# A change to a kernel

A Trainium2 kernel in raw Bass. Each change is traced through the code before it is run; then its result is given, and at the end why.

## The inputs

From the reference program:

~~~python
D_MODEL = 1024
BATCH = 1
SEQ = 512
DEPTH = 2
GRID_W = 64
CHUNK = 128
Q_BLOCK = 128
N_HEADS = 8
N_KV_HEADS = 2
HEAD_DIM = 64
GQA_GROUP = N_HEADS // N_KV_HEADS
ATTN_WIDTH = N_HEADS * HEAD_DIM
KV_WIDTH = N_KV_HEADS * HEAD_DIM
SG_HEADS = 8
SG_HEAD_DIM = 64
SG_WIDTH = SG_HEADS * SG_HEAD_DIM
MIX_WIDTH = ATTN_WIDTH + SG_WIDTH
IN_WIDTH = ATTN_WIDTH + 2 * KV_WIDTH + 2 * SG_WIDTH
D_FF = 2816
CONV_W = 3
ROPE_THETA = 10000.0
EPS = 1e-6
MIX_WIDTH_2 = D_MODEL
ATTN_HEAD_DIM = 64
ATTN_WIDTH_2 = MIX_WIDTH_2 // 4
ATTN_HEADS = ATTN_WIDTH_2 // ATTN_HEAD_DIM
DILATED_PATTERNS = ((128, 1), (512, 4), (2048, 16))
CONV_CH = MIX_WIDTH_2 // 4
CONV_WIDTH = 31
GDN_HEAD_DIM = 128
GDN_WIDTH = MIX_WIDTH_2 - ATTN_WIDTH_2 - CONV_CH
GDN_HEADS = GDN_WIDTH // GDN_HEAD_DIM
GDN_CONV_WIDTH = 4
GDN_CHUNK = 64
FFN_HIDDEN = ((8 * D_MODEL + 3 * 256 - 1) // (3 * 256)) * 256
IN_WIDTH_2 = sum(IN_SPLIT_SIZES)
RMS_EPS = 1e-6
LN_EPS = 1e-5
L2_EPS = 1e-6
def setup_inputs(seed=0):
    out = dict(first_inputs(seed))
    for name, value in second_inputs(seed + 1).items():
        if name != "x":
            out[name + "_2"] = value
    return out
def setup_inputs(seed=0):
    import zlib
    import numpy as np
    out = dict(_drawn_inputs(seed))
    spreads = {}
    factors = {}
    for name, (base, spread) in spreads.items():
        noise = np.random.default_rng([zlib.crc32(name.encode()), seed]).standard_normal(out[name].shape)
        drawn = base * np.exp(spread * noise) if base else spread * noise
        out[name] = jnp.asarray(drawn.astype(out[name].dtype))
    for name, factor in factors.items():
        out[name] = (out[name] * factor).astype(out[name].dtype)
    return out
~~~

## The kernel

This version passes the check below. Parts that the changes do not touch are left out, as marked.

~~~python
import math
from contextlib import ExitStack
import concourse.bass as bass
from concourse import mybir
P = 128
F32 = mybir.dt.float32
F32R = mybir.dt.float32r
BF16 = mybir.dt.bfloat16
ALU = mybir.AluOpType
ACT = mybir.ActivationFunctionType
AX = mybir.AxisListType.X
ds = bass.ds
class Signal:
    def __init__(self, sem, per=1, base=0):
        self.sem, self.per, self.base = sem, per, base
    def at(self, layer, i):
        return layer * self.per + (i + (self.base + 1))
class Order:
    def __init__(self, eng, sem, begun):
        self.eng, self.sem, self.n, self.last, self.begun = eng, sem, 0, None, begun
# ... lines 21 to 24 left out
    def told(self, ins, signal, layer, i):
        ins.then_inc(signal.sem, 1)
        self.last = (signal.sem, signal.at(layer, i))
# ... lines 28 to 30 left out
    def wait_alone(self, sem, value, own=None):
# ... lines 32 to 42 left out
def network(nc, D, out, stop=None):
    SEQ, DM = D["x"].shape[1:]
    DEPTH = D["w_in"].shape[0]
    KD = DM // P
    TB = SEQ // P
# ... lines 48 to 60 left out
    NF = FF // P
# ... lines 62 to 64 left out
    PAIRS_IN, PAIRS_O, PAIRS_UP, PAIRS_DOWN = N_IN // 2, KD // 2, HALF, KD // 2
# ... lines 66 to 72 left out
    GT = D["gdn_short_conv_2"].shape[1]
# ... lines 74 to 77 left out
    NC, NA, NG = CC // P, AH // 2, 3 * GH
# ... lines 79 to 83 left out
    OFF_UP2 = [OFF_O2 + PAIRS_O + hf * (PAIRS_UP + PAIRS_DOWN) for hf in range(2)]
    OFF_DOWN2 = [o + PAIRS_UP for o in OFF_UP2]
    PAIRS2 = OFF_DOWN2[1] + PAIRS_DOWN
    BASE2 = DEPTH * PAIRS1
    PAIRS = BASE2 + DEPTH * PAIRS2
    D_DW, D_BIAS = 0, CT * NC
    D_LNG, D_LNB = D_BIAS + NC, D_BIAS + 2 * NC
    D_SC = D_BIAS + 3 * NC
    D_ON = D_SC + GT * NG
    N_PD = D_ON + 1
    with ExitStack() as ctx:
        def sb(name, shape, dt=F32, on=ctx):
            return on.enter_context(nc.sbuf_tensor(name, shape, dt))
        def sem(name, per=1):
            return Signal(ctx.enter_context(nc.semaphore(name)), per)
        def again(signal, per):
            return Signal(signal.sem, per, DEPTH * signal.per)
        ps = ctx.enter_context(nc.psum_tensor("ps", [P, 8, SEQ], F32))
        ACC, STAT, ROT, TRN = (0, 1), (2, 3), (4, 5), (6, 7)
        x = sb("x_sb", [P, KD, SEQ])
        h_hi, h_lo = sb("h_hi", [P, KD, SEQ], F32R), sb("h_lo", [P, KD, SEQ], F32R)
# ... lines 105 to 108 left out
        ssq = sb("ssq", [P, SEQ])
        sqt = sb("sqt", [P, 2, SEQ])
        lnt = sb("lnt", [P, SEQ])
        ident = sb("ident", [P, P])
        ones = sb("ones", [P, P])
        blk = sb("blk", [P, P])
        negones = sb("negones", [P, P], F32R)
        eps = sb("eps", [P, 2])
        GENS = 4 * DEPTH + 1
        gains = sb("gains", [P, GENS * KD + 2 * DEPTH * KD])
        pa = sb("pa", [P, DEPTH, 14])
        pb = sb("pb", [P, DEPTH, 2 * 2 * NF])
        pc = sb("pc", [P, DEPTH, 2 * 2 * NF])
# ... lines 122 to 132 stand in the diff
        w_loaded = [sem(f"w_loaded{s}") for s in range(2)]
        w_hi_ready = sem("w_hi_ready")
        w_lo_ready = sem("w_lo_ready")
        unit_done = sem("unit_done")
        acc_free = sem("acc_free")
        sq_ready, ssq_done = sem("sq_ready", KD), sem("ssq_done", KD)
        hhi_ready, h_ready = sem("hhi_ready", KD), sem("h_ready", KD)
# ... lines 140 to 209 left out
        def gain(i):
            return gains[:, i:i + 1] if isinstance(i, int) else gains[:, ds(i, 1)]
# ... lines 212 to 214 left out
        with ExitStack() as on:
            xs = sb("xs", [P, TB, DM], on=on)
            rows = sb("rows", [P, 9, P], on=on)
        N_GAINS = GENS * KD + 2 * DEPTH * KD
        ROWS = [N_GAINS] + [14, 4 * NF, 4 * NF, N_PD] * DEPTH
        COLS = [gains[:]] + [t[:, l, :] for l in range(DEPTH) for t in (pa, pb, pc, pd)]
        N_ROWS = len(ROWS)
        with ExitStack() as on:
# ... lines 223 to 243 left out
            rope = sb("rope", [P, 2, SEQ], on=on)
            perm = sb("perm", [P, P], on=on)
# ... lines 246 to 290 left out
        lt, p1, mrs2, msq2 = eg, dm, kb, sqt
# ... lines 292 to 294 left out
        state = ypad[:, 1, 0:GH * P].rearrange("p (h d) -> p h d", d=P)
        states = (state, *(t.rearrange("p (h d) -> p h d", d=P) for t in (mrs2[:, 1, :], eg[:, 0, :])))
        decayed = mrs2[:, 0, :].rearrange("p (h d) -> p h d", d=P)
        og = xT
# ... lines 299 to 308 stand in the diff
                        g = (b * DEPTH + l) * 2 + i
                        yield rows[g * KD:(g + 1) * KD, 0, :], by_rows(D[name][l])
# ... lines 311 to 316 stand in the diff
                        yield rows[i:i + 1, a, r * HD:(r + 1) * HD], D[name][l:l + 1, :]
                yield rows[2:2 + NS, a, :], by_rows(D["sg_norm_g"][l].rearrange("h d -> (h d)"))
                yield rows[2 + NS:2 + NS + NQ, a, :], by_rows(D["attn_out_g"][l])
                yield rows[2 + NS + NQ:2 + 2 * NS + NQ, a, :], by_rows(D["sg_out_g"][l])
                yield rows[0:2 * NF, a + 1, :], by_rows(D["conv_w"][l, 0])
                yield rows[2 * NF:4 * NF, a + 1, :], by_rows(D["conv_w"][l, 1])
                yield rows[0:2 * NF, a + 2, :], by_rows(D["conv_w"][l, 2])
                yield rows[2 * NF:4 * NF, a + 2, :], by_rows(D["conv_b"][l])
                yield rows[D_DW:D_BIAS, a + 3, :], by_rows(D["conv_dw_2"][l].rearrange("t c -> (t c)"))
                for at, name in ((D_BIAS, "conv_dw_bias_2"), (D_LNG, "conv_norm_gain_2"), (D_LNB, "conv_norm_bias_2")):
                    yield rows[at:at + NC, a + 3, :], by_rows(D[name][l])
                yield rows[D_SC:D_ON, a + 3, :], by_rows(D["gdn_short_conv_2"][l].rearrange("t c -> (t c)"))
# ... lines 329 to 335 stand in the diff
            return wv[name][ds(layer, 1), :, k0:k0 + kt, ds(col, P)].rearrange("l p k n -> p (l k) n")
        def plan1(layer):
            yield 0, 1, KD, lambda j, s: weight("w_in", layer, 0, KD, j * 2 * P + (NQ + 1 - s) * P)
            for at, tile0 in ((1, 0), (1 + NQ // 2, NQ + 2 + NS), (1 + NQ // 2 + NS // 2, NQ + 2)):
                yield at, 2, KD, lambda j, s, t=tile0: weight("w_in", layer, 0, KD, j * 2 * P + (t + s) * P)
            yield OFF_O, PAIRS_O, KD, lambda j, s: weight("w_o", layer, 0, KD, j * 2 * P + s * P)
            for hf in range(2):
                yield OFF_UP[hf], PAIRS_UP, KD, lambda j, s, hf=hf: weight(
                    "w_up", layer, 0, KD, j * P + (s * NF + hf * HALF) * P)
                yield OFF_DOWN[hf], PAIRS_DOWN, HALF, lambda j, s, hf=hf: weight(
                    "w_down", layer, hf * HALF, HALF, j * 2 * P + s * P)
        mixed = [t[:, i, :] for t, n in ((ya, NA), (yc, NC), (og, GH)) for i in range(n)]
        def plan2(layer):
            yield 0, NA, KD, lambda j, s: weight("w_in_2", layer, 0, KD, j * 2 * P + s * P)
            yield NA, NC, KD, lambda j, s: weight("w_in_2", layer, 0, KD, j * 2 * P + (3 * NA + s) * P)
            yield NA + NC, NA // 2, KD, lambda j, s: weight("w_in_2", layer, 0, KD, j * 2 * P + (2 * NA + s) * P)
            rest = NA + NC + NA // 2
            yield rest, PAIRS_IN2 - rest, KD, lambda j, s: weight("w_in_2", layer, 0, KD, j * 2 * P + (2 * rest + s) * P)
            yield OFF_O2, PAIRS_O, KD, lambda j, s: weight("w_out_2", layer, 0, KD, j * 2 * P + s * P)
            for hf in range(2):
                yield OFF_UP2[hf], PAIRS_UP, KD, lambda j, s, hf=hf: weight(
                    ("w_gate_2", "w_up_2")[s], layer, 0, KD, j * P + hf * HALF * P)
                yield OFF_DOWN2[hf], PAIRS_DOWN, HALF, lambda j, s, hf=hf: weight(
                    "w_down_2", layer, hf * HALF, HALF, j * 2 * P + s * P)
        block = ctx.enter_context(nc.Block())
        @block.sync
        def _(sp):
            def load(v, s, kt, src):
# ... lines 364 to 379 stand in the diff
                        with sp.Fori(j0, j1) as j:
                            for s in range(2):
                                load(BASE2 + L * PAIRS2 + off + j, s, kt, src(j, s))
                    if off == 0:
                        pairs(0, n)
                        sp.wait_ge(consts_made.sem, 1)
                        sp.wait_ge(rstd_ready.sem, rstd_ready.at(L * 2 + 2 * DEPTH, 0))
                        sp.dma_start(wab[:], D["w_in_2"].rearrange("l (k p) n -> l p k n", p=P)[ds(L, 1), :, :, N_IN2 * P:N_IN2 * P + 2 * GH]
# ... lines 388 to 393 left out
            for n0, n1 in STORES:
                sp.wait_ge(out_kept.sem, n1)
                sp.dma_start(out[0].rearrange("(t p) d -> p t d", p=P)[:, :, n0 * P:n1 * P],
                             xs[:, :, n0 * P:n1 * P]).then_inc(out_stored.sem, 16)
            sp.wait_ge(out_stored.sem, len(STORES) * 16)
            for s in range(2):
# ... lines 400 to 405 stand in the diff
            pool.dma_start(lev[:], D["c_lev"].rearrange("a p n -> p a n")).then_inc(c2_cast.sem, 16)
            pool.dma_start(rope2[:], D["c_rope2"].rearrange("a p n -> p a n")).then_inc(c2_loaded.sem, 16)
            pool.dma_start(perm2[:], D["c_perm2"]).then_inc(c2_loaded.sem, 16)
            pool.dma_start(tri[:], D["c_tri"]).then_inc(c2_loaded.sem, 16)
            def post_low(p, i):
# ... lines 411 to 413 left out
                nc.gpsimd.tensor_tensor(h_lo[:, n, :], pad[i % 2][:, 0:SEQ], h_hi[:, n, :].bitcast(F32),
                                        ALU.subtract).then_inc(plo_pool.sem, 1)
            def post_square_sum(p, n):
# ... lines 417 to 419 left out
                nc.gpsimd.tensor_tensor(ssq[:], sqt[:, 0, :] if n == 1 else ssq[:], sqt[:, n % 2, :], ALU.add)\
# ... lines 421 to 430 left out
            for L in range(DEPTH):
# ... lines 432 to 460 left out
        def _(pe):
            pe.sem_inc(unit_done.sem, 2)
            def unit(v, s, kt, rhs_hi, rhs_lo, wait_rhs):
# ... lines 464 to 466 left out
                pe.wait_ge(acc_free.sem, v * 2 + (s + 1))
# ... lines 468 to 471 left out
                pe.wait_ge(w_lo_ready.sem, v * 2 + (s + 3))
# ... lines 473 to 478 left out
            def first_pair(v, rhs_hi, rhs_lo, wait_rhs, early, late, before, early_low=False):
                def product(k, s, w, r, start=False, stop=False):
                    return pe.matmul(ps[:, ACC[s], :], w[s][:, k, :], r[:, k, :], start=start, stop=stop)
                def high(k, s):
                    product(k, s, whi, rhs_hi, start=k == early[0])
                    product(k, s, whi, rhs_lo)
                pe.wait_ge(w_hi_ready.sem, v * 2 + 1)
                pe.wait_ge(w_lo_ready.sem, v * 2 + 3)
                pe.wait_ge(acc_free.sem, v * 2 + 1)
                for k in early:
                    wait_rhs(k, 0)
                    high(k, 0)
                    product(k, 0, wlo, rhs_hi)
                pe.wait_ge(w_hi_ready.sem, v * 2 + 2)
                pe.wait_ge(acc_free.sem, v * 2 + 2)
                for k in early:
                    high(k, 1)
                low_left = [*early, *late]
                if early_low:
                    pe.wait_ge(w_lo_ready.sem, v * 2 + 4)
                    for k in early:
                        product(k, 1, wlo, rhs_hi)
                    low_left = late
                for k in late:
                    if k == before[0]:
                        before[1]()
                    wait_rhs(k, 0)
                    high(k, 0)
                    mm = product(k, 0, wlo, rhs_hi, stop=k == late[-1])
                    if k == late[-1]:
                        mm.then_inc(unit_done.sem, 1)
                    high(k, 1)
                pe.wait_ge(w_lo_ready.sem, v * 2 + 4)
                for k in low_left:
                    mm = product(k, 1, wlo, rhs_hi, stop=k == low_left[-1])
                mm.then_inc(unit_done.sem, 1)
# ... lines 515 to 531 stand in the diff
                            mm = product(k, s, wlo, rhs_hi, stop=s == 0 and k == KD - 1)
                        if s == 0 and k == KD - 1:
                            mm.then_inc(unit_done.sem, 1)
                for k in range(KD - 3, KD):
                    mm = product(k, 1, wlo, rhs_hi, stop=k == KD - 1)
                mm.then_inc(unit_done.sem, 1)
            def post_norm_sum(p):
                pe.wait_ge(pssq_done.sem, pssq_done.at(p, KD - 4))
                pe.matmul(ps[:, STAT[0], :], ones[:], ssq[:], start=True, stop=False)
                pe.wait_ge(psq_ready.sem, psq_ready.at(p, KD - 2))
                pe.matmul(ps[:, STAT[0], :], ones[:], sqt[:, 0, :], start=False, stop=False)
                pe.wait_ge(psq_ready.sem, psq_ready.at(p, KD - 1))
                pe.matmul(ps[:, STAT[0], :], ones[:], sqt[:, 1, :], start=False, stop=True).then_inc(stat_ready.sem, 1)
            def need_post(p):
                def wait(k, s):
                    if s == 0 and k in LOW_DVE:
                        pe.wait_ge(plo_dve.sem, plo_dve.at(p, LOW_DVE.index(k)))
                    elif s == 0:
                        pe.wait_ge(plo_pool.sem, plo_pool.at(p, LOW_POOL.index(k)))
                return wait
            def need_h(gen):
                def wait(k, s):
# ... lines 554 to 576 stand in the diff
                        pe.wait_ge(rstd_ready.sem, rstd_ready.at(L * 2, 0))
                    if i >= 2:
                        pe.wait_ge(qkrs_ready.sem, qkrs_ready.at(L, i - 2))
                    pe.matmul(ps[:, STAT[i % 2], :], blk[:], msq[:, i % 2, :], start=True, stop=True).then_inc(qkstat_ready.sem, 1)
                def partners(i):
# ... lines 582 to 584 left out
                    pe.matmul(ps[:, ROT[i % 2], :], perm[:], zk[:] if i == 0 else zq[:, i - 1, :],
                              start=True, stop=True).then_inc(rot_ready.sem, 1)
                def gated_sums(t):
# ... lines 588 to 592 left out
                    pe.matmul(ps[:, STAT[t % 2], :], blk[:], msq[:, t % 2, :], start=True, stop=True).then_inc(vvstat_ready.sem, 1)
                def turn_spatial():
                    pe.wait_ge(sgw_loaded.sem, L * 16 + 16)
                    for b in range(2):
                        for i in range(4):
                            mm = pe.transpose(ps[:, TRN[b], i * P:(i + 1) * P], sgw[:, 4 * b + i, :], ident[:])
                        mm.then_inc(wT_ready.sem, 1)
                def turn_values():
                    pe.wait_ge(acc_free.sem, V * 2 + 3)
                    pe.wait_ge(wT_kept.sem, wT_kept.at(L, 0))
                    for kt in range(TB):
                        mm = pe.transpose(ps[:, TRN[0], kt * P:(kt + 1) * P], zv[:, kt * P:(kt + 1) * P], ident[:])
# ... lines 605 to 616 left out
                def mix(t):
# ... lines 618 to 620 left out
                    if t < 2:
                        pe.wait_ge(acc_free.sem, V * 2 + N_IN + 2)
# ... lines 623 to 715 left out
                first_pair(V + OFF_O, a_hi, a_lo, need_merged, range(NQ, NQ + NS), range(NQ), (0, lambda: mixer_sum(NS + 3)),
                           early_low=True)
                with pe.Fori(1, PAIRS_O) as j:
                    for s in range(2):
                        unit(V + OFF_O + j, s, KD, a_hi, a_lo, need_merged)
                first_pair(V + OFF_UP[0], h_hi, h_lo, need_h(L * 2 + 1), range(KD - 2), range(KD - 2, KD),
                           (KD - 1, lambda: norm_sum(L * 2 + 1)))
                for hf in range(2):
                    with pe.Fori(1 - hf, PAIRS_UP) as j:
                        for s in range(2):
                            unit(V + OFF_UP[hf] + j, s, KD, h_hi, h_lo, need_h(L * 2 + 1))
# ... lines 727 to 729 left out
                    first_pair(V + OFF_DOWN[hf], a_hi, a_lo, need_a, range(HALF - 1), [HALF - 1], (None, None))
                    with pe.Fori(1, PAIRS_DOWN) as j:
                        for s in range(2):
                            unit(V + OFF_DOWN[hf] + j, s, HALF, a_hi, a_lo, need_a)
            for L in range(DEPTH):
                V = BASE2 + L * PAIRS2
                G = L * 2 + 2 * DEPTH
                need_in = need_h(G) if L == 0 else need_post(2 * L - 1)
# ... lines 738 to 744 stand in the diff
                    for k in range(KD):
                        for n, (w, r) in enumerate(((wab_hi, h_hi), (wab_lo, h_hi), (wab_hi, h_lo))):
                            mm = pe.matmul(ps[0:2 * GH, TRN[0], :], w[:, k, :], r[:, k, :],
                                           start=(k == 0 and n == 0), stop=(k == KD - 1 and n == 2))
                    mm.then_inc(ab_ready.sem, 1)
                def turn_gates():
                    pe.wait_ge(ab_kept.sem, ab_kept.at(L, 0))
                    for tb in range(TB):
                        mm = pe.transpose(ps[:, TRN[1], tb * P:(tb + 1) * P], probs2[:, 0, tb * P:(tb + 1) * P], ident[:])
                    mm.then_inc(abT_ready.sem, 1)
                def partners(i):
                    pe.wait_ge(acc_free.sem, V * 2 + i + 3)
# ... lines 757 to 760 left out
                    pe.matmul(ps[:, ROT[i % 2], :], perm2[:], za[:, i, :], start=True, stop=True).then_inc(rot2_ready.sem, 1)
                def turn_values():
                    pe.wait_ge(acc_free.sem, V * 2 + 3 * NA + 2 * NC + 2)
                    pe.wait_ge(ab_kept.sem, ab_kept.at(L, 0))
                    pe.wait_ge(gate_in.sem, gate_in.at(L, 0))
                    for i in range(NA):
                        for kt in range(TB):
                            mm = pe.transpose(ps[:, TRN[i], kt * P:(kt + 1) * P], za[:, 2 * NA + i, kt * P:(kt + 1) * P], ident[:])
                        mm.then_inc(v2T_ready.sem, 1)
                def scores(h, b):
# ... lines 771 to 776 left out
                    for i in range(2):
                        qb = 2 * b + i
                        pe.matmul(ps[:, STAT[i], :], qkr2[r:r + 64, t, qb * P:(qb + 1) * P], qkr2[r:r + 64, NA + t, :],
# ... lines 780 to 805 left out
                def l2_sums(i):
# ... lines 807 to 809 left out
                    pe.matmul(ps[:, (STAT + ROT)[i % 4], :], ones[:], l2s[:, i % 4, :], start=True, stop=True).then_inc(l2stat.sem, 1)
                def decay_sums():
# ... lines 812 to 816 left out
                    pe.matmul(ps[:, TRN[0], NCOL:2 * NCOL], ones[:], gflat, start=True, stop=True).then_inc(G_ready.sem, 1)
# ... lines 818 to 844 left out
                pe.wait_ge(acc_free.sem, V * 2 + N_IN2 + 2)
# ... lines 846 to 963 left out
                for c in range(NCH):
                    at = slice(c * CH, (c + 1) * CH)
                    pe.wait_ge(state_ready.sem, state_ready.at(L, c))
                    for h in range(GH):
                        mm = pe.matmul(ps[:, ROT[c % 2], h * P:(h + 1) * P], wTf[:, h, at], states[c % 3][:, h, :],
# ... lines 969 to 972 left out
                    if c < NCH - 1:
                        pe.wait_ge(vn_ready.sem, vn_ready.at(L, c))
                        for h in range(GH):
                            mm = pe.matmul(ps[:, TRN[c % 2], h * P:(h + 1) * P], kout[:, h, c, :], vns[c % 2][:, h, :],
# ... lines 977 to 981 left out
                for h in range(GH):
# ... lines 983 to 985 left out
                    pe.matmul(ps[:, STAT[h % 2], :], ones[:], msq2[:, h % 2, :], start=True, stop=True).then_inc(ogstat.sem, 1)
# ... lines 987 to 989 left out
                def post_sum(i):
                    pe.wait_ge(yssq_done.sem, yssq_done.at(L, i * (KD - 1) + KD - 2))
                    pe.matmul(ps[:, STAT[1], :], ones[:], prod[:], start=True, stop=False)
                    pe.wait_ge(ysq_ready.sem, ysq_ready.at(L, i * KD + KD - 1))
                    pe.matmul(ps[:, STAT[1], :], ones[:], cv[1][:], start=False, stop=True).then_inc(ystat_ready.sem, 1)
                with pe.Fori(0, PAIRS_O) as j:
# ... lines 996 to 1002 stand in the diff
                            unit(V + OFF_UP2[hf] + j, s, KD, h_hi, h_lo, need_post(2 * L))
                    def need_a2(k, s, hf=hf):
                        if s == 0:
                            pe.wait_ge(a2_ready.sem, a2_ready.at(L, hf * HALF + k))
                    first_pair(V + OFF_DOWN2[hf], a_hi, a_lo, need_a2, range(HALF - 1), [HALF - 1], (None, None))
                    with pe.Fori(1, PAIRS_DOWN) as j:
# ... lines 1009 to 1011 left out
            for n in range(KD):
                pe.wait_ge(x2_ready.sem, x2_ready.at(DEPTH - 1, KD + n))
                if n >= 2:
                    pe.wait_ge(out_kept.sem, n - 1)
                for tb in range(TB):
                    mm = pe.transpose(ps[:, ACC[n % 2], tb * P:(tb + 1) * P], x[:, n, tb * P:(tb + 1) * P], ident[:])
                mm.then_inc(out_turned.sem, 1)
# ... lines 1019 to 1028 stand in the diff
                act.activation(whi[s][:, 0:kt, :], raw[s][:, 0:kt, :], ACT.Copy).then_inc(w_hi_ready.sem, 1)
            def rs(dst, src, width, e=0):
                act.activation(lnt[:], src, ACT.Ln, bias=eps[:, e:e + 1], scale=1.0 / width).then_inc(act_step.sem, 1)
                order.n += 1
                act.wait_ge(act_step.sem, order.n)
                return act.activation(dst, lnt[:], ACT.Exp, scale=-0.5)
            def logs_and_exps():
                act.preload_act_table_set("natural_log_exp_and_others")
            def norm_rstd(gen):
                logs_and_exps()
                act.wait_ge(stat_ready.sem, stat_ready.at(gen, 0))
                order.settle()
# ... lines 1041 to 1057 stand in the diff
                act.wait_ge(params_kept.sem, N_ROWS)
                act.dma_start(sgw, D["sg_w"][ds(L, 1)].rearrange("l h p q -> p (l h) q")).then_inc(sgw_loaded.sem, 16)
                for r in range(2):
                    act.dma_start(sgb[64 * r:64 * r + 64, :, :],
                                  D["sg_b"][ds(L, 1), r::2, :].to_broadcast([64, NS, P])).then_inc(sgb_loaded.sem, 16)
                norm_rstd(L * 2)
                def head_rs(i, stat, rsig):
                    act.wait_ge(stat.sem, stat.at(L, i))
                    order.settle()
                    order.told(rs(mrs[:, i % 2, :], ps[:, STAT[i % 2], :], HD), rsig, L, i)
                def qk_square(i):
                    act.wait_ge(acc_free.sem, V * 2 + i + 4)
                    if i >= 2:
                        act.wait_ge(qkstat_ready.sem, qkstat_ready.at(L, i - 2))
                    order.told(act.activation(msq[:, i % 2, :], zk[:] if i == 0 else zq[:, i - 1, :], ACT.Square), qksq_ready, L, i)
# ... lines 1073 to 1088 left out
                def gelu(i):
                    z = vv[:, i, :] if i < NS else u[:, i - NS, :]
                    act.wait_ge(acc_free.sem, V * 2 + (NQ + 2 + i + 3))
# ... lines 1092 to 1219 left out
                with act.Fori(0, PAIRS_O) as j:
                    for s in range(2):
                        hi_next(V + OFF_O + 1 + j, s, KD)
                        split_h(L * 2 + 1, j * 2 + s, s, lambda: act.wait_ge(acc_free.sem, (V + OFF_O + j) * 2 + (s + 3)))
                norm_rstd(L * 2 + 1)
                order.restart()
                for hf in range(2):
                    def centered_tap(j, s, kt, hf=hf):
# ... lines 1228 to 1233 left out
                        act.wait_ge(acc_free.sem, v * 2 + (s + 3))
                        col = s * NF + hf * HALF + j
                        act.activation(cv[s][:], pad[s][:, 1:SEQ + 1], ACT.Identity,
                                       scale=param(pb, L, 2 * NF + col), bias=param(pc, L, 2 * NF + col))\
# ... lines 1238 to 1255 left out
                    def drain(j, kt, hf=hf):
                        v = V + OFF_DOWN[hf] + j
                        for s in range(2):
                            hi_next(v + 1, s, kt)
                            if hf == 1:
                                split_h(L * 2 + 2, j * 2 + s, s, lambda: act.wait_ge(acc_free.sem, v * 2 + (s + 3)))
# ... lines 1262 to 1264 left out
            for L in range(DEPTH):
                V = BASE2 + L * PAIRS2
                G = L * 2 + 2 * DEPTH
# ... lines 1268 to 1319 left out
                for i in range(N_IN2):
                    hi_next(V + (i // 2 + 1), i % 2, KD)
                    n = i - 3 * NA - 2 * NC
                    if 0 <= n < NG:
                        act.wait_ge(acc_free.sem, V * 2 + i + 3)
                        order.told(act.activation(gqkv[n], zp[:, n % 2, GT - 1:GT - 1 + SEQ], ACT.Copy,
                                                  scale=param(pd, L, D_SC + (GT - 1) * NG + n)), sc_center, L, n)
# ... lines 1327 to 1333 left out
                    if i == 8:
                        for t in range(NC):
                            act.wait_ge(acc_free.sem, V * 2 + (2 * NA + NC + t + 3))
# ... lines 1337 to 1394 left out
                for c in range(NCH):
# ... lines 1396 to 1398 left out
                    if c == 0:
# ... lines 1400 to 1402 left out
                        for h in range(GH):
                            act.wait_ge(acc_free.sem, V * 2 + (N_IN2 - GH + h + 3))
# ... lines 1405 to 1429 left out
                def post_square(i, v, j, s):
                    act.wait_ge(acc_free.sem, v * 2 + (s + 3))
# ... lines 1432 to 1434 left out
                    act.activation(cv[s][:], tile(y, n), ACT.Square).then_inc(ysq_ready.sem, 1)
# ... lines 1436 to 1449 left out
                def post_norm(i, gen):
# ... lines 1451 to 1453 left out
                    def square(n):
                        if n >= 2:
                            act.wait_ge(pssq_done.sem, pssq_done.at(p, max(n - 3, 0)))
                        act.activation(sqt[:, n % 2, :], x[:, n, :], ACT.Square).then_inc(psq_ready.sem, 1)
                    def high(n):
# ... lines 1459 to 1464 left out
                        act.activation(h_hi[:, n, :], x[:, n, :], ACT.Identity, scale=gain(gen * KD + n)).then_inc(phhi_ready.sem, 1)
# ... lines 1466 to 1480 left out
                for hf in range(2):
                    def feed2(j, kt, hf=hf):
# ... lines 1483 to 1487 left out
                        act.wait_ge(acc_free.sem, v * 2 + 3)
# ... lines 1489 to 1496 left out
                    if hf == 0:
                        with act.Fori(0, PAIRS_DOWN - 1) as j:
                            for s in range(2):
                                hi_next(V + OFF_DOWN2[hf] + 1 + j, s, HALF)
                        for s in range(2):
                            hi_next(V + OFF_DOWN2[hf] + PAIRS_DOWN, s, KD)
                    else:
                        post_squares(1, V + OFF_DOWN2[hf], 0, HALF)
                        with act.Fori(1, PAIRS_DOWN - 1) as j:
                            post_squares(1, V + OFF_DOWN2[hf] + j, j, HALF)
                        last_post_squares(1, V + OFF_DOWN2[hf] + PAIRS_DOWN - 1)
                if L + 1 < DEPTH:
                    post_norm(1, G + 2)
                else:
                    post_rstd(1)
                    for n in range(KD):
                        act.wait_ge(out_turned.sem, n + 1)
                        act.activation(xs[:, :, n * P:(n + 1) * P], ps[:, ACC[n % 2], :].rearrange("p (t d) -> p t d", d=P),
                                       ACT.Copy).then_inc(out_kept.sem, 1)
        @block.vector
        def _(dve):
            order = Order(dve, dve_step.sem, consts_made)
# ... lines 1519 to 1521 left out
            dve.memset(rows[:], 1.0).then_inc(dve_step.sem, 1)
            order.n, order.last = 4, (dve_step.sem, 4)
            order.settle()
            dve.tensor_scalar(negones[:], ones[:], -1.0, None, ALU.mult).then_inc(consts_made.sem, 1)
            dve.wait_ge(consts_made.sem, 1)
            dve.sem_inc(acc_free.sem, 2)
            dve.sem_inc(w_lo_ready.sem, 2)
            def low(v, s, kt):
# ... lines 1530 to 1540 stand in the diff
                    dve.wait_ge(ssq_done.sem, ssq_done.at(gen, n - 1))
                if first:
                    ins = dve.tensor_copy(ssq[:], sqt[:, s, :])
                else:
                    ins = dve.tensor_tensor(ssq[:], ssq[:], sqt[:, s, :], ALU.add)
                order.told(ins, ssq_done, gen, n)
            def low_half(gen, n):
                dve.wait_ge(hhi_ready.sem, hhi_ready.at(gen, n))
                ins = dve.scalar_tensor_tensor(tile(h_lo, n), tile(x, n), gain(gen * KD + n),
                                               tile(h_hi, n).bitcast(F32), ALU.mult, ALU.subtract)
                order.told(ins, h_ready, gen, n)
# ... lines 1552 to 1561 stand in the diff
                dve.wait_ge(rstd_ready.sem, rstd_ready.at(L * 2, 0))
                dests = [zv[:], zk[:]] + [t[:, i, :] for t, m in ((zq, NQ), (vv, NS), (u, NS)) for i in range(m)]
                def qk_norm(i):
                    z = dests[i + 1]
# ... lines 1566 to 1568 left out
                def qk_rotary(i):
# ... lines 1570 to 1572 left out
                    order.told(dve.tensor_tensor(t2[:], ps[:, ROT[i % 2], :], rope[:, 1, :], ALU.mult), rot_used, L, i)
                    order.step(dve.tensor_tensor(t1[:], z, rope[:, 0, :], ALU.mult))
                    order.settle()
                    order.told(dve.tensor_tensor(z, t1[:], t2[:], ALU.add), rope_ready, L, i)
                def qk_low(i):
                    dve.wait_ge(qr_ready.sem, qr_ready.at(L, i))
                    if i == 0:
                        order.step(dve.tensor_tensor(kl[0][:], kd[0], kr[0][:].bitcast(F32), ALU.subtract))
                        order.told(dve.tensor_tensor(kl[1][:], kd[1], kr[1][:].bitcast(F32), ALU.subtract), ql_ready, L, 0)
                    else:
                        order.step(dve.tensor_tensor(qab[64:128, i - 1, 0, :], zq[0:64, i - 1, :],
                                                     qab[0:64, i - 1, 0, :].bitcast(F32), ALU.subtract))
                        order.told(dve.tensor_tensor(qab[0:64, i - 1, 1, :], zq[64:128, i - 1, :],
                                                     qab[64:128, i - 1, 1, :].bitcast(F32), ALU.subtract), ql_ready, L, i)
# ... lines 1587 to 1590 left out
                for i, z in enumerate(dests):
                    dve.wait_ge(unit_done.sem, V * 2 + i + 3)
                    dve.tensor_tensor(z, ps[:, ACC[i % 2], :], rstd[:], ALU.mult).then_inc(acc_free.sem, 1)
                    order.last = (acc_free.sem, V * 2 + i + 3)
# ... lines 1595 to 1677 left out
                def residual(v, s, n):
                    dve.wait_ge(unit_done.sem, v * 2 + (s + 3))
                    dve.tensor_tensor(tile(x, n), tile(x, n), ps[:, ACC[s], :], ALU.add).then_inc(acc_free.sem, 1)
                    order.last = (acc_free.sem, v * 2 + (s + 3))
# ... lines 1682 to 1698 left out
                for hf in range(2):
                    def scaled(j, s, hf=hf):
                        v = V + OFF_UP[hf] + j
                        dve.wait_ge(unit_done.sem, v * 2 + (s + 3))
                        dve.tensor_tensor(pad[s][:, 1:SEQ + 1], ps[:, ACC[s], :], rstd[:], ALU.mult).then_inc(acc_free.sem, 1)
# ... lines 1704 to 1717 left out
                    def gated_low(j, hf=hf):
                        t = hf * HALF + j
                        dve.wait_ge(ahi_ready.sem, ahi_ready.at(L, t))
                        dve.tensor_tensor(tile(a_lo, j), prod[:], tile(a_hi, j).bitcast(F32), ALU.subtract).then_inc(a_ready.sem, 1)
# ... lines 1722 to 1760 left out
            for L in range(DEPTH):
                V = BASE2 + L * PAIRS2
                G = L * 2 + 2 * DEPTH
# ... lines 1764 to 1773 left out
                def project(i, dst):
                    dve.wait_ge(unit_done.sem, V * 2 + i + 3)
                    order.settle()
                    dve.tensor_tensor(dst, ps[:, ACC[i % 2], :], rstd[:], ALU.mult).then_inc(acc_free.sem, 1)
                    order.last = (acc_free.sem, V * 2 + i + 3)
# ... lines 1779 to 1844 left out
                def taps(k0, k1):
                    for k in range(k0, k1):
                        order.settle()
                        for t in range(NC):
                            w = param(pd, L, D_DW + k * NC + t)
                            src = ypad[:, t, k:k + SEQ]
# ... lines 1851 to 2001 left out
                def branch(i, v, j, more, kt):
                    for s in range(2):
# ... lines 2004 to 2009 left out
                        ins.then_inc(acc_free.sem, 1)
                        order.last = (acc_free.sem, v * 2 + (s + 3))
# ... lines 2012 to 2026 left out
                def post_norm(i, gen, more):
                    def post_low(n):
                        dve.wait_ge(phhi_ready.sem, phhi_ready.at(2 * L + i, n))
                        dve.scalar_tensor_tensor(h_lo[:, n, :], x[:, n, :], gain(gen * KD + n), h_hi[:, n, :].bitcast(F32),
                                                 ALU.mult, ALU.subtract).then_inc(plo_dve.sem, 1)
# ... lines 2032 to 2049 left out
                for hf in range(2):
                    def scaled2(j, s, hf=hf):
                        v = V + OFF_UP2[hf] + j
                        dve.wait_ge(unit_done.sem, v * 2 + (s + 3))
                        dve.tensor_tensor(cv[s][:], ps[:, ACC[s], :], rstd[:], ALU.mult).then_inc(acc_free.sem, 1)
                    def gated2(j, hf=hf):
# ... lines 2056 to 2058 left out
                        dve.wait_ge(acc_free.sem, v * 2 + 4)
                        dve.tensor_tensor(prod[:], cv[0][:], cv[1][:], ALU.mult).then_inc(prod2_ready.sem, 1)
                    def gated2_low(j, hf=hf):
                        t = hf * HALF + j
                        dve.wait_ge(a2hi_ready.sem, a2hi_ready.at(L, t))
                        dve.tensor_tensor(tile(a_lo, j), prod[:], tile(a_hi, j).bitcast(F32), ALU.subtract).then_inc(a2_ready.sem, 1)
# ... lines 2065 to 2090 left out
def constants(seq, head_dim, grid_w, theta, patterns):
    import numpy as np
    f = np.float32
    ident = np.eye(P, dtype=f)
    blk = np.kron(np.eye(2, dtype=f), np.ones((64, 64), f))
# ... lines 2096 to 2098 left out
    rope, perm = np.zeros((2, P, seq), f), np.zeros((P, P), f)
# ... lines 2100 to 2104 left out
        rope[0, p], rope[1, p] = np.cos(ang), np.sin(ang) * (f(-1) if i < half // 2 else f(1))
# ... lines 2106 to 2118 left out
    low = lambda n: np.where(n > 0, f(0), f(-1e30))
# ... lines 2120 to 2124 left out
def kernel(**inputs):
# ... lines 2126 to 2132 left out
    D = {n[3:]: nc.dram_tensor(n, a.shape, mybir.dt.from_np(a.dtype), kind="ExternalInput").ap() for n, a in arrays.items()}
# ... lines 2134 to 2137 left out
~~~

## The check

Each version is built for the chip and then run in the instruction-level simulator with its race detector on. The run must end, and the outputs must be finite and agree with the reference within bounds. A version can fail by a data race, a semaphore race, a deadlock, NaN or inf, wrong values, a read of memory that it has not written, or a refusal by the build. The simulator fills memory that was never written with NaN and refuses most reads of bytes that still belong to an earlier tile.

## Change 1, to the kernel above

~~~diff
--- before.py
+++ after.py
@@ -122,11 +122,11 @@
         pd = sb("pd", [P, DEPTH, N_PD])
         gate_par = sb("gate_par", [P, 2, DEPTH, GH])
         sb("align_a", [P, 16])
-        setup_loaded = sem("setup_loaded")
+        first_loaded, setup_loaded = sem("first_loaded"), sem("setup_loaded")
         consts_made = sem("consts_made")
         params_turned = sem("params_turned")
         params_kept = sem("params_kept")
-        x_loaded = sem("x_loaded")
+        x_loaded = [sem(f"x_loaded{c}") for c in range(2)]
         x_turned = sem("x_turned")
         x_ready = sem("x_ready", KD)
         act_step, dve_step, pool_step = sem("act_step"), sem("dve_step"), sem("pool_step")
@@ -299,10 +299,7 @@
         gqkv = [t[:, i, :] for t in (gq, gk, gv) for i in range(GH)]
         def by_rows(src):
             return src.rearrange("(r p) -> r p", p=P)
-        def setup_rows():
-            for dst, name in ((ident, "c_ident"), (blk, "c_blk"), (perm, "c_perm")):
-                yield dst[:], D[name]
-            yield rope[:], D["c_rope"].rearrange("a p n -> p a n")
+        def first_rows():
             for l in range(DEPTH):
                 for b, names in enumerate((("attn_norm_g", "ffn_norm_g"), ("attn_pre_norm_2", "ffn_pre_norm_2"))):
                     for i, name in enumerate(names):
@@ -311,6 +308,12 @@
                 for i, name in enumerate(("attn_post_norm_2", "ffn_post_norm_2")):
                     g = GENS + 2 * l + i
                     yield rows[g * KD:(g + 1) * KD, 0, :], by_rows(D[name][l])
+        def setup_tables():
+            for dst, name in ((blk, "c_blk"), (perm, "c_perm")):
+                yield dst[:], D[name]
+            yield rope[:], D["c_rope"].rearrange("a p n -> p a n")
+        def setup_rows():
+            for l in range(DEPTH):
                 a = 1 + 4 * l
                 for i, name in enumerate(("q_norm_g", "k_norm_g")):
                     for r in range(2):
@@ -329,7 +332,8 @@
                 yield rows[D_ON:N_PD, a + 3, :], by_rows(D["gdn_out_norm_2"][l])
             for i, name in enumerate(("gdn_a_log_2", "gdn_dt_bias_2")):
                 yield gate_par[:, i, :, :], D[name].unsqueeze(0).to_broadcast([P, DEPTH, GH])
-        SETUP = [16 * sum(1 for _ in setup_rows())]
+        FIRST = 16 * (1 + sum(1 for _ in first_rows()))
+        SETUP = 16 * (sum(1 for _ in setup_tables()) + sum(1 for _ in setup_rows()))
         wv = {n: D[n].rearrange("l (k p) n -> l p k n", p=P) for n in
               ("w_in", "w_o", "w_up", "w_down", "w_in_2", "w_out_2", "w_gate_2", "w_up_2", "w_down_2")}
         def weight(name, layer, k0, kt, col):
@@ -364,16 +368,17 @@
                 sp.wait_ge(w_lo_ready.sem, v * 2 + (s + 1))
                 sp.wait_ge(consts_made.sem, 1)
                 sp.dma_start(raw[s][:, 0:kt, :], src).then_inc(w_loaded[s].sem, 16)
-            sp.dma_start(xs[:], D["x"][0].rearrange("(t p) d -> p t d", p=P)).then_inc(x_loaded.sem, 16)
-            sp.wait_ge(consts_made.sem, 1)
-            for n, (dst, src) in enumerate(setup_rows()):
-                if n % 2 == 1:
-                    sp.dma_start(dst, src).then_inc(setup_loaded.sem, 16)
-            with sp.Fori(0, DEPTH) as L:
+            for c in range(2):
+                sp.dma_start(xs[:, :, c * SEQ:(c + 1) * SEQ], D["x"][0].rearrange("(t p) d -> p t d", p=P)[:, :, c * SEQ:(c + 1) * SEQ])\
+                    .then_inc(x_loaded[c].sem, 16)
+            for L in range(DEPTH):
                 for off, n, kt, src in plan1(L):
                     with sp.Fori(0, n) as j:
                         for s in range(2):
                             load(L * PAIRS1 + off + j, s, kt, src(j, s))
+                    if L == 0 and off == 0:
+                        for dst, from_ in setup_rows():
+                            sp.dma_start(dst, from_).then_inc(setup_loaded.sem, 16)
             with sp.Fori(0, DEPTH) as L:
                 for off, n, kt, src in plan2(L):
                     def pairs(j0, j1, off=off, kt=kt, src=src):
@@ -400,6 +405,12 @@
                 sp.wait_ge(w_loaded[s].sem, 16 * (PAIRS + 1))
         @block.gpsimd
         def _(pool):
+            for n in range(1, KD):
+                pool.wait_ge(sq_ready.sem, sq_ready.at(0, n))
+                if n > 1:
+                    pool.wait_ge(ssq_done.sem, ssq_done.at(0, n - 1))
+                nc.gpsimd.tensor_tensor(ssq[:], sqt[:, 0, :] if n == 1 else ssq[:], sqt[:, n % 2, :], ALU.add)\
+                    .then_inc(ssq_done.sem, 2 if n == 1 else 1)
             pool.wait_ge(h_ready.sem, h_ready.at(2 * DEPTH, KD - 1))
             for dst, name in ((mask_s, "c_mask_s"), (mask_t, "c_mask_t"), (times, "c_times"), (ident_b, "c_ident")):
                 pool.dma_start(dst[:], D[name]).then_inc(c2_cast.sem, 16)
@@ -515,17 +526,16 @@
             def norm_sum(gen):
                 pe.wait_ge(ssq_done.sem, ssq_done.at(gen, KD - 1))
                 pe.matmul(ps[:, STAT[0], :], ones[:], ssq[:], start=True, stop=True).then_inc(stat_ready.sem, 1)
-            def stream_pair(v, rhs_hi, rhs_lo, wait_rhs, before_last):
+            def stream_pair(v, rhs_hi, rhs_lo, wait_rhs, before):
                 def product(k, s, w, r, start=False, stop=False):
                     return pe.matmul(ps[:, ACC[s], :], w[s][:, k, :], r[:, k, :], start=start, stop=stop)
-                for s in range(2):
-                    pe.wait_ge(w_lo_ready.sem, v * 2 + (s + 3))
-                    pe.wait_ge(acc_free.sem, v * 2 + (s + 1))
                 for k in range(KD):
-                    if k == KD - 1:
-                        before_last()
+                    before(k)
                     wait_rhs(k, 0)
                     for s in range(2):
+                        if k == 0:
+                            pe.wait_ge(w_lo_ready.sem, v * 2 + (s + 3))
+                            pe.wait_ge(acc_free.sem, v * 2 + (s + 1))
                         product(k, s, whi, rhs_hi, start=k == 0)
                         product(k, s, whi, rhs_lo)
                         if s == 0 or k < KD - 3:
@@ -554,23 +564,41 @@
                     if s == 0:
                         pe.wait_ge(h_ready.sem, h_ready.at(gen, k))
                 return wait
-            pe.wait_ge(setup_loaded.sem, SETUP[0])
+            XB = ROT + TRN
+            def turn_x(n):
+                pe.wait_ge(x_loaded[n // TB].sem, 16)
+                if n >= 4:
+                    pe.wait_ge(h_ready.sem, h_ready.at(0, n - 4))
+                    pe.wait_ge(sq_ready.sem, sq_ready.at(0, n - 4))
+                for tb in range(TB):
+                    mm = pe.transpose(ps[:, XB[n % 4], tb * P:(tb + 1) * P], xs[:, tb, n * P:(n + 1) * P], ident[:])
+                mm.then_inc(x_turned.sem, 1)
+            def turn_rows(i):
+                if i == 1:
+                    pe.wait_ge(setup_loaded.sem, SETUP)
+                if i >= 5:
+                    pe.wait_ge(params_kept.sem, i - 3)
+                r, at = ROWS[i], i % 4 * P
+                pe.transpose(ps[:, STAT[1], at:at + r], rows[0:r, i, :], ident[0:r, 0:r]).then_inc(params_turned.sem, 1)
+            def before_tile(k):
+                if k + 4 < KD:
+                    turn_x(k + 4)
+                if k >= 4:
+                    turn_rows(2 * k - 7)
+                    turn_rows(2 * k - 6)
+                if k == KD - 1:
+                    norm_sum(0)
+            pe.wait_ge(first_loaded.sem, FIRST)
             pe.wait_ge(consts_made.sem, 1)
-            for i, r in enumerate(ROWS):
-                bank = TRN[i % 2]
-                if i >= 2:
-                    pe.wait_ge(params_kept.sem, i - 1)
-                pe.transpose(ps[:, bank, 0:r], rows[0:r, i, :], ident[0:r, 0:r]).then_inc(params_turned.sem, 1)
-            pe.wait_ge(x_loaded.sem, 16)
-            for n in range(KD):
-                if n >= 2:
-                    pe.wait_ge(x_ready.sem, n - 1)
-                for tb in range(TB):
-                    mm = pe.transpose(ps[:, ROT[n % 2], tb * P:(tb + 1) * P], xs[:, tb, n * P:(n + 1) * P], ident[:])
-                mm.then_inc(x_turned.sem, 1)
-            with pe.Fori(0, DEPTH) as L:
+            turn_rows(0)
+            for n in range(4):
+                turn_x(n)
+            for L in range(DEPTH):
                 V = L * PAIRS1
-                first_pair(V, h_hi, h_lo, need_h(L * 2), range(KD - 2), range(KD - 2, KD), (KD - 1, lambda: norm_sum(L * 2)))
+                if L == 0:
+                    stream_pair(V, h_hi, h_lo, need_h(0), before_tile)
+                else:
+                    first_pair(V, h_hi, h_lo, need_h(L * 2), range(KD - 2), range(KD - 2, KD), (KD - 1, lambda: norm_sum(L * 2)))
                 def head_sums(i):
                     pe.wait_ge(qksq_ready.sem, qksq_ready.at(L, i))
                     if i == 0:
@@ -738,7 +766,7 @@
                 if L == 0:
                     first_pair(V, h_hi, h_lo, need_in, range(KD - 2), range(KD - 2, KD), (KD - 1, lambda: norm_sum(G)))
                 else:
-                    stream_pair(V, h_hi, h_lo, need_in, lambda: post_norm_sum(2 * L - 1))
+                    stream_pair(V, h_hi, h_lo, need_in, lambda k: k == KD - 1 and post_norm_sum(2 * L - 1))
                 def gate_columns():
                     pe.wait_ge(rstd_ready.sem, rstd_ready.at(G, 0))
                     pe.wait_ge(wab_split.sem, wab_split.at(L, 1))
@@ -996,7 +1024,7 @@
                     for s in range(2):
                         unit(V + OFF_O2 + j, s, KD, a_hi, a_lo, need_merged2)
                 post_sum(0)
-                stream_pair(V + OFF_UP2[0], h_hi, h_lo, need_post(2 * L), lambda: post_norm_sum(2 * L))
+                stream_pair(V + OFF_UP2[0], h_hi, h_lo, need_post(2 * L), lambda k: k == KD - 1 and post_norm_sum(2 * L))
                 for hf in range(2):
                     with pe.Fori(1 - hf, PAIRS_UP) as j:
                         for s in range(2):
@@ -1019,10 +1047,12 @@
         @block.scalar
         def _(act):
             order = Order(act, act_step.sem, consts_made)
+            act.dma_start(ident[:], D["c_ident"]).then_inc(first_loaded.sem, 16)
             act.wait_ge(consts_made.sem, 1)
-            for n, (dst, src) in enumerate(setup_rows()):
-                if n % 2 == 0:
-                    act.dma_start(dst, src).then_inc(setup_loaded.sem, 16)
+            for dst, src in first_rows():
+                act.dma_start(dst, src).then_inc(first_loaded.sem, 16)
+            for dst, src in setup_tables():
+                act.dma_start(dst, src).then_inc(setup_loaded.sem, 16)
             def hi_next(v, s, kt):
                 act.wait_ge(w_loaded[s].sem, v * 16 + 16)
                 act.wait_ge(unit_done.sem, v * 2 + (s + 1))
@@ -1041,17 +1071,21 @@
                 order.told(rs(rstd[:], ps[:, STAT[0], :], DM), rstd_ready, gen, 0)
             def split_h(gen, n, s, wait_x):
                 wait_x()
-                if not (isinstance(gen, int) and n < 2):
-                    act.wait_ge(ssq_done.sem, ssq_done.at(gen, n - 2))
+                act.wait_ge(ssq_done.sem, ssq_done.at(gen, n - 2))
                 act.activation(sqt[:, s, :], tile(x, n), ACT.Square).then_inc(sq_ready.sem, 1)
                 act.activation(tile(h_hi, n), tile(x, n), ACT.Identity, scale=gain(gen * KD + n))\
                     .then_inc(hhi_ready.sem, 1)
-            for s in range(2):
-                hi_next(0, s, KD)
-            act.wait_ge(consts_made.sem, 1)
-            act.wait_ge(params_kept.sem, N_ROWS)
+            XB = ROT + TRN
+            act.wait_ge(params_kept.sem, 1)
             for n in range(KD):
-                split_h(0, n, n % 2, lambda n=n: act.wait_ge(x_ready.sem, n + 1))
+                if n == 2:
+                    for s in range(2):
+                        hi_next(0, s, KD)
+                act.wait_ge(x_turned.sem, n + 1)
+                act.activation(h_hi[:, n, :], ps[:, XB[n % 4], :], ACT.Identity, scale=gain(n)).then_inc(hhi_ready.sem, 1)
+                if n >= 2:
+                    act.wait_ge(ssq_done.sem, ssq_done.at(0, n - 2))
+                act.activation(sqt[:, n % 2, :], ps[:, XB[n % 4], :], ACT.Square).then_inc(sq_ready.sem, 1)
             with act.Fori(0, DEPTH) as L:
                 V = L * PAIRS1
                 act.wait_ge(unit_done.sem, V * 2 + 2)
@@ -1530,11 +1564,10 @@
                 dve.wait_ge(w_hi_ready.sem, v * 2 + (s + 1))
                 dve.tensor_tensor(wlo[s][:, 0:kt, :], raw[s][:, 0:kt, :], whi[s][:, 0:kt, :].bitcast(F32),
                                   ALU.subtract).then_inc(w_lo_ready.sem, 1)
-            for i, r in enumerate(ROWS):
+            def keep_rows(i):
                 dve.wait_ge(params_turned.sem, i + 1)
-                dve.tensor_copy(COLS[i], ps[:, TRN[i % 2], 0:r]).then_inc(params_kept.sem, 1)
-            for s in range(2):
-                low(0, s, KD)
+                dve.tensor_copy(COLS[i], ps[:, STAT[1], i % 4 * P:i % 4 * P + ROWS[i]]).then_inc(params_kept.sem, 1)
+            keep_rows(0)
             def grown(gen, n, s, first):
                 dve.wait_ge(sq_ready.sem, sq_ready.at(gen, n))
                 if not first:
@@ -1552,10 +1585,20 @@
             def tail(gen, n, s, first):
                 grown(gen, n, s, first)
                 low_half(gen, n)
+            XB = ROT + TRN
             for n in range(KD):
                 dve.wait_ge(x_turned.sem, n + 1)
-                order.told(dve.tensor_copy(x[:, n, :], ps[:, ROT[n % 2], :]), x_ready, 0, n)
-                tail(0, n, n % 2, n == 0)
+                order.told(dve.tensor_copy(x[:, n, :], ps[:, XB[n % 4], :]), x_ready, 0, n)
+                dve.wait_ge(hhi_ready.sem, hhi_ready.at(0, n))
+                if n == 0:
+                    dve.wait_ge(params_kept.sem, 1)
+                order.told(dve.scalar_tensor_tensor(h_lo[:, n, :], ps[:, XB[n % 4], :], gain(n), h_hi[:, n, :].bitcast(F32),
+                                                    ALU.mult, ALU.subtract), h_ready, 0, n)
+                if n in (2, 3):
+                    low(0, n - 2, KD)
+                if n >= 4:
+                    keep_rows(2 * n - 7)
+                    keep_rows(2 * n - 6)
             order.restart()
             with dve.Fori(0, DEPTH) as L:
                 V = L * PAIRS1
~~~

### Trace

1. Hunks in order.
   - Semaphores: `first_loaded` is new and `x_loaded` becomes two.
   - Generators: the setup is split into `first_rows`, `setup_tables` and `setup_rows`, with counts FIRST and SETUP.
   - SP: x arrives in two column halves. The layer loop is unrolled in Python, and `setup_rows` is issued after pair 0.
   - Pool: sums the gen-0 squares into `ssq`, with a first increment of 2.
   - PE: `stream_pair` takes `before(k)` and waits at k == 0. `turn_x` uses banks 4 to 7. `turn_rows` uses bank 3 at columns `i % 4 * P`. The L loop is unrolled.
   - ACT: loads ident, the first rows and the tables, then makes `h_hi` and the squares straight from PSUM.
   - DVE: `keep_rows` reads bank 3. x and `h_lo` come from PSUM, with `low` at n = 2, 3.

2. Do the DMA counts match? FIRST is ident plus all of `first_rows`, and both are issued by ACT on `first_loaded`. SETUP is the tables (ACT) plus `setup_rows` (SP), 16 each. PE waits for the full totals, so partial engine increments cannot release it. With ident, the generators together yield the old set.

3. Can a row DMA race `memset(rows)`? ACT waits `consts_made` 1 before `first_rows`. SP's `load` waits `consts_made` 1 before it reaches `setup_rows`. The memset precedes that increment through `order.settle()`. Closed. ident goes out earlier, and only its DMA writes it in the printed lines.

4. The tables need a consumer wait. `turn_rows(1)` waits for SETUP, so PE's later `blk` and `perm` uses follow it. DVE's rope use comes after `unit_done` of pair 0, which PE raises after that wait.

5. Row indices: k = 4, 5, 6, 7 give rows 1-2, 3-4, 5-6, 7-8. With DEPTH 2, ROWS has 1 + 8 = 9 entries, so all are covered. Row 0 has GENS*KD + 2*DEPTH*KD = 72 + 32 = 104 columns, and 4*NF = 88. Both fit a 128-column slot. DVE calls `keep_rows` with the same numbers.

6. Slot reuse in bank 3: row 4 reuses row 0's slot with no wait of its own, since the test is `i >= 5`. `keep_rows(0)` precedes DVE's `h_ready` work, and PE already waited for `h_ready` before k = 5. Row 5 waits `params_kept` 2, meaning rows 0 and 1 are kept. Row 8 waits 5, meaning rows 0 to 4 are kept. The bytes are safe.

7. Does PE write bank 3 while DVE reads it? `turn_rows(1)` increments, and `turn_rows(2)` follows at columns 256 onward while DVE may read columns 128 onward. The bytes are disjoint but the bank and quadrants are shared. The Trainium skill's PSUM page says such an overlap raises `PSUM_COLLISION` on silicon, at disjoint columns too. This stays open as the main risk. No bytes are in conflict; whether the simulator enforces the bank rule is not shown.

8. x banks: `turn_x(0..3)` uses banks 4, 5, 6, 7. `x_loaded[n // TB]` covers 512 columns per half, with TB = 4. `turn_x(4)` rewrites bank 4 after `h_ready` 1 and `sq_ready` 1. DVE's subtract follows its copy of the same bank, and the square is ACT's second read. DVE also waited `hhi_ready`, so ACT's first read is done. All four reads are ordered. `turn_x(7)` waits 4 and 4, the same way.

9. ACT and DVE both wait only `x_turned` n + 1 and then read one bank. These are reads of identical bytes, so no data race. The collision rule of step 7 covers reads as well, so the risk on a chip is real.

10. Square sums. Pool n = 1 waits `sq_ready` 2 and adds 2, then n = 2..7 add 1 each, total 8, which is what `norm_sum(0)` wants. ACT n = 2 waits 1, n = 3 waits 2, n = 4 waits 3 (pool n = 2 has read slot 0). n = 7 waits 6 (pool n = 5 has read slot 1). Pool's own read after write is waited: n = 2 waits 2 and n = 7 waits 7.

11. Is the increment of 2 legal? The skill's overview states increments of 1 for compute semaphores. No printed builder check refuses 2, and `sem_inc` with 2 is used elsewhere. It is a small risk.

12. `ssq_done` now has two incrementers. Pool's eight precede `norm_sum(0)`, then `rstd_ready`, then DVE's gen-1 work, so no wait mixes them. In gen 1, `split_h` at n = 0 waits 8 - 1 = 7, when pool n = 6 has read slot 0. n = 1 waits 8.

13. Deadlock in the prologue? PE turns row 0 and x 0..3 after only the loads on `first_loaded` and `x_loaded` and DVE's `consts_made`. DVE keeps row 0, giving `params_kept` 1, and ACT does n = 0, 1. Before n = 2 ACT runs `hi_next(0, s)`, which needs `w_loaded` 16 and `unit_done` 1 and 2, and PE adds 2 at the start. SP's load waits `w_lo_ready` 1 and 2, given by `sem_inc`. DVE runs `low(0, 0)` at n = 2 and `low(0, 1)` at n = 3, both on turned banks. PE at k = 0 waits `w_lo_ready` 3 and 4, reachable.

14. Middle and end. DVE n = 4 needs `x_turned` 5, issued before k = 0. It tells `h_ready` 5, then waits `params_turned` 2 and 3. PE issues those in `before(4)`, needing `h_ready` 4 for k = 3 and `setup_loaded` at SETUP. `before(6)` needs `params_kept` 2 and 3, from `keep_rows(1)` and `(2)` before DVE's n = 5. At k = 7, rows 7 and 8 need 4 and 5, kept after n = 5. The wait for `h_ready` 8 needs rows 5 and 6 kept, both already turned. No cycle. Rows 7 and 8 are kept afterwards.

15. Overlaid buffers: `rows` and `xs` may share bytes with later ones. ACT's sgw and sgb DMAs wait `params_kept` N_ROWS, so every row transpose is done, and all `turn_x` precede them on PE. DVE's z writes wait `unit_done` 3, also later than all turning. The exact overlay lines are left out.

16. Reuse of banks 2 to 7 in layer 0: `norm_sum(0)` waits for pool, hence all squares. k = 7 waits `h_ready` 8, hence all DVE x reads. `head_sums(1)` writes bank 3 after `qksq_ready`, whose z DVE produced after `keep_rows(8)`.

17. New operands: the subtract has one PSUM tensor plus an SBUF `h_hi`, within the one-PSUM-input rule. Pool touches only SBUF. ACT reads PSUM and writes SBUF. `gain(n)` is guarded by `params_kept` 1 on ACT and DVE.

18. `stream_pair` for its other callers: the lambdas run the norm sum at k == KD - 1 as before. The weight and bank waits move after `wait_rhs` at k == 0 but still precede each first product. `low` follows `whi`, so the wait for wlo covers whi.

19. Weighing: counts, slots and wait cycles all close, and values are unchanged but for how they are produced. The riskiest new access is `turn_rows` beside `keep_rows` in bank 3. The `params_kept.sem, i - 3` wait closes the bytes but not the bank. The forecast is a pass, with a reported bank conflict as the chief alternative.

Verdict before the run: it passes the check (chance of passing: 63 in 100).

### Result

The version failed with a data race.

~~~text
PsumBankConflict: PSUM bank conflict (core 0): Activation READ(ps) and the earlier DVE READ(ps) both use PSUM bank 4, partitions 0-31, and nothing orders them: the earlier instruction is DVE instruction #7 and engine Activation is only synchronized with DVE instructions through #6.
Prior Instruction I-12276 : DVE TensorCopy wait:S[x_turned]>=1 out=[dt.float32@x_sb_set:[[4096, 128], [1, 512]]] in=[dt.float32@ps_set+2048:[[4096, 128], [1, 512]]]  update:S[x_ready]++1
Current Instruction I-9206 : ACT Activation wait:S[x_turned]>=1 out=[dt.float32r@h_hi_set:[[4096, 128], [1, 512]]] in=[dt.float32@ps_set+2048:[[4096, 128], [1, 512]], 0, dt.float32@gains_set:[[104, 128], [1, 1]], 0] func=ActivationFunctionType.Identity  update:S[hhi_ready]++1
~~~

## Trying a fix

Step 9 found it: DVE's `x` copy #7 and ACT's `h_hi` read of bank 4 share only `x_turned` 1. `x_ready` must order ACT after the copy, `sq_ready` DVE's subtract after both ACT reads. Step 7's bank 3 needs pairwise handover.

~~~diff
--- before.py
+++ after.py
@@ -577,6 +577,6 @@
                 if i == 1:
                     pe.wait_ge(setup_loaded.sem, SETUP)
-                if i >= 5:
-                    pe.wait_ge(params_kept.sem, i - 3)
+                if i % 2 == 1:
+                    pe.wait_ge(params_kept.sem, i)
                 r, at = ROWS[i], i % 4 * P
                 pe.transpose(ps[:, STAT[1], at:at + r], rows[0:r, i, :], ident[0:r, 0:r]).then_inc(params_turned.sem, 1)
@@ -1083,4 +1083,5 @@
                         hi_next(0, s, KD)
                 act.wait_ge(x_turned.sem, n + 1)
+                act.wait_ge(x_ready.sem, x_ready.at(0, n))
                 act.activation(h_hi[:, n, :], ps[:, XB[n % 4], :], ACT.Identity, scale=gain(n)).then_inc(hhi_ready.sem, 1)
                 if n >= 2:
@@ -1566,5 +1567,5 @@
                                   ALU.subtract).then_inc(w_lo_ready.sem, 1)
             def keep_rows(i):
-                dve.wait_ge(params_turned.sem, i + 1)
+                dve.wait_ge(params_turned.sem, i + 1 + i % 2)
                 dve.tensor_copy(COLS[i], ps[:, STAT[1], i % 4 * P:i % 4 * P + ROWS[i]]).then_inc(params_kept.sem, 1)
             keep_rows(0)
@@ -1591,4 +1592,5 @@
                 order.told(dve.tensor_copy(x[:, n, :], ps[:, XB[n % 4], :]), x_ready, 0, n)
                 dve.wait_ge(hhi_ready.sem, hhi_ready.at(0, n))
+                dve.wait_ge(sq_ready.sem, sq_ready.at(0, n))
                 if n == 0:
                     dve.wait_ge(params_kept.sem, 1)
~~~

Each x bank now passes from PE to DVE's copy, ACT's two reads and DVE's subtract; bank 3 passes in row pairs. `turn_x(7)` precedes every row pair, so DVE's tiles 4 to 7 need no later PE work, and DVE's wait for `sq_ready` rests only on Pool sums of earlier squares: no cycle. The remaining risk is a second fault in the overlaid buffers or the left-out lines. A pass is likelier than not. Chance of passing: 80 in 100.

The patched version passed the check.

The run confirms both handovers together; nothing was run on a chip, nor was the bank 3 hunk alone. The patch cures the fault by giving up the overlap of ACT and DVE on a tile; PE's and DVE's older `sq_ready` and `hhi_ready` waits become redundant. "share only `x_turned` 1": ACT also waits `params_kept` 1. "need no later PE work": tile 5 follows `keep_rows(2)`, which needs `turn_rows(2)`. "rests only on Pool sums": also `x_ready`, `w_loaded`.

## Why change 1 failed

The Trainium skill's PSUM page gives the rule: two engines may not touch one bank and quadrant at the same time, two reads included. A chip could be harmed too, if the reads overlap in time: the page reports the collision error and mostly wrong data. Before the change ACT waited for `x_ready` and squared `tile(x, n)` in SBUF, so DVE alone read those banks.

The trace in hindsight. Step 9 went wrong. It found the exact pair and closed it as "reads of identical bytes, so no data race", though it said in the same step that the collision rule covers reads. Step 8's "All four reads are ordered" holds only against PE's next write; ACT's Square was unordered with both DVE reads. Step 7 left enforcement open; the result shows that the check's race detector fails a version for an unordered bank access. The two `x_turned` waits and the shared `XB[n % 4]` showed the fault before the run.

The bank 3 suspicion of step 7 was likely a second fault by the same rule, though no run showed it: `turn_rows(2)` may write while `keep_rows(1)` reads. Step 6's "The bytes are safe" does not answer it. The patched version lacks it: for odd i, PE waits for `params_kept` at i before it turns a pair of rows, and DVE waits for `params_turned` at i + 2 before it copies the first of them, so the two alternate. The kernel before the change alternated `TRN[i % 2]`, waiting for `i - 1`. Step 19 then ranked a certain missing order below a pass.

To carry over. When a change lets a second engine read or write a PSUM bank directly, look for an order, direct or through a chain of waits, between the two engines' accesses to each bank and quadrant that they share, even when both only read or touch different columns.
